# A change to a kernel

A Trainium2 kernel in Tile. Each change is traced through the code before it is run; then its result is given, and at the end why.

## The inputs

From the reference program:

~~~python
D_MODEL = 1024
BATCH = 1
SEQ = 512
DEPTH = 1
D_MIX = D_MODEL
D_PLE = 256
DA = D_MIX // 2
HA = 4
DA_V = DA // HA
DA_QK = DA_V // 2
DB = D_MIX - DA
HB = 16
DB_H = DB // HB
D_IN = 3 * DA + 3 * DB
GRID_W = 64
WIN_R = 8
WIN_C = 16
Q_COLS = 16
K_COLS = 32
ROPE_THETA = 10000.0
EPS = 1e-6
Q_BLOCK = 128
NEG = -1e30
N_GROUPS = 4
EXPERTS_PER_GROUP = 8
N_EXPERTS = N_GROUPS * EXPERTS_PER_GROUP
TOP_K = 2
D_EXPERT = 512
MOE_BLOCK = 128
DEPTH_2 = 2
CTX_LEN = 256
NORM_EPS = 1e-6
N_MIXERS = 2
GQA_HEADS = 16
GQA_KV_HEADS = 4
GQA_GROUP = GQA_HEADS // GQA_KV_HEADS
GQA_HEAD_DIM = 64
GQA_WIDTH = GQA_HEADS * GQA_HEAD_DIM
GQA_KV_WIDTH = GQA_KV_HEADS * GQA_HEAD_DIM
GQA_IN_COLS = 2 * GQA_KV_WIDTH + 2 * GQA_WIDTH
GQA_CTX_COLS = 2 * GQA_KV_WIDTH
MLA_HEADS = 16
MLA_NOPE = 64
MLA_ROPE = 32
MLA_V = 64
MLA_Q_LORA = 384
MLA_KV_LORA = 256
MLA_WIDTH = MLA_HEADS * MLA_V
MLA_CTX_COLS = MLA_KV_LORA + MLA_ROPE
MLA_IN_COLS = MLA_CTX_COLS + MLA_Q_LORA + MLA_WIDTH
def setup_inputs(seed=0):
    out = dict(first_inputs(seed))
    for name, value in second_inputs(seed + 1).items():
        if name != "x":
            out[name + "_2"] = value
    return out
def setup_inputs(seed=0):
    import zlib
    import numpy as np
    out = dict(_drawn_inputs(seed))
    spreads = {}
    factors = {'g_qa': 3.269,
     'g_ka': 3.58,
     'lam_k2': 8.0,
     'g_qb': 8.0,
     'g_kb': 8.0,
     'rpb': 2.919,
     'g_plg': 8.0,
     'g_ple': 6.802,
     'ctx_2': 7.205,
     'c_ctx_2': 2.834,
     'l0_b_mod_2': 8.0,
     'l0_norm_2': 8.0,
     'l0_q_norm_2': 8.0,
     'l0_k_norm_2': 8.0,
     'l1_b_mod_2': 8.0,
     'l1_norm_2': 8.0,
     'l1_kv_a_norm_2': 8.0,
     'l1_q_a_norm_2': 8.0,
     'l1_w_q_b_2': 4.831,
     'l1_q_norm_2': 8.0,
     'l1_k_nope_norm_2': 8.0,
     'l1_k_rope_norm_2': 8.0}
    for name, (base, spread) in spreads.items():
        noise = np.random.default_rng([zlib.crc32(name.encode()), seed]).standard_normal(out[name].shape)
        drawn = base * np.exp(spread * noise) if base else spread * noise
        out[name] = __import__('jax').numpy.asarray(drawn.astype(out[name].dtype))
    for name, factor in factors.items():
        out[name] = (out[name] * factor).astype(out[name].dtype)
    return out
~~~

## The kernel

This version passes the check below. Parts that the changes do not touch are left out, as marked.

~~~python
# ... lines 1 to 5 stand in the diff
from concourse.bass import ds
from concourse.masks import make_identity
from concourse._compat import with_exitstack
F32 = mybir.dt.float32
F32R = mybir.dt.float32r
BF16 = mybir.dt.bfloat16
I32 = mybir.dt.int32
U32 = mybir.dt.uint32
AF = mybir.ActivationFunctionType
OP = mybir.AluOpType
# ... lines 16 to 18 left out
P = 128
S = 512
NC4 = S // P
D = 1024
L = 256
E = 32
FE = 512
SLOT = 64
NBLK = 48
EPS = 1e-6
NEG = -1e30
PADV = 4096.0
# ... lines 31 to 37 stand in the diff
    def hi(self, k, c):
        return self.t[c][0][:, k]
    def lo(self, k, c):
        return self.t[c][1][:, k]
class ByFeat:
    def __init__(self, tiles, per):
        self.t, self.per = tiles, per
    def hik(self, k):
        return self.t[k // self.per][:, 0, k % self.per]
    def lok(self, k):
        return self.t[k // self.per][:, 1, k % self.per]
# ... lines 49 to 53 left out
def block_kernel(ctx: ExitStack, tc: tile.TileContext, I, out, dbg=None):
    nc = tc.nc
    dbg = dbg or (lambda name, ap: None)
    cst = ctx.enter_context(tc.tile_pool(name="cst", bufs=1))
# ... lines 58 to 60 left out
    dr = ctx.enter_context(tc.tile_pool(name="dr", bufs=1, space=DRAM))
# ... lines 62 to 65 left out
        def f(shape, dt=F32, name=p):
            return pool[p].tile(shape, dt, name=name, tag=p)
        return f
    XT, RAW, W, Y, K3, T2 = (allocator(p) for p in pool)
    def SM(shape, tag, dt=F32, bufs=2):
        return sm.tile(shape, dt, name=tag, tag=tag, bufs=bufs)
# ... lines 72 to 77 left out
    def TP(dt=F32):
        return (D1 if beside[0] else T1)(dt)
# ... lines 80 to 82 left out
    def row_bc(src, n, offset=0):
        return ap_of(src, offset, [[0, P], [1, n]])
    def load(dst, src):
        nc.sync.dma_start(dst, src)
    store = load
    def rows(c):
        return slice(c * P, (c + 1) * P)
    def mm(o, l, r, start, stop):
# ... lines 91 to 105 stand in the diff
        if n <= 4:
            nc.gpsimd.tensor_tensor(y, m, mhalf.to_broadcast([P, n]), op=OP.pow)
            return y
        nc.vector.tensor_scalar(y.bitcast(I32), m.bitcast(I32), 1, None, op0=OP.logical_shift_right)
        nc.vector.tensor_scalar(y.bitcast(I32), y.bitcast(I32), -1, 0x5F3759DF, op0=OP.mult, op1=OP.add)
        for _ in range(3):
            nc.vector.scalar_tensor_tensor(u, m, -0.5, y, op0=OP.mult, op1=OP.mult)
            nc.vector.tensor_mul(u, u, y)
# ... lines 114 to 121 stand in the diff
            while 2 * len(self.raw) < self.nk and n != 0:
                k0 = 2 * len(self.raw)
                kn = min(2, self.nk - k0)
                t = RAW([P, kn, self.ncol], name="raw")
                o = 0
                for c0, m in self.ranges:
                    load(t[:, :, o:o + m], self.view[:, k0:k0 + kn, c0:c0 + m])
                    o += m
                self.raw.append(t)
                n = n and n - 1
# ... lines 132 to 142 stand in the diff
        def chunk(self, c):
            o = self.ps()[:, :self.ncol]
            X, nk = self.X, self.nk
            for k in range(nk):
                hi, lo = (t[:, k % 2] for t in self.sp[k // 2])
                mm(o, X.hi(k, c), hi, k == 0, False)
                mm(o, X.hi(k, c), lo, False, False)
                mm(o, X.lo(k, c), hi, False, k == nk - 1)
            self.evac(c, o)
    lo_flip, lo_mod = [0], [4]
    def run_blocks(ds_, done=None, nxt=()):
        for _ in blocks(ds_, done, nxt):
            pass
    def blocks(ds_, done=None, nxt=()):
        q = list(ds_) + list(nxt)
        q[0].load().split()
        for i, d in enumerate(ds_):
            n = q[i + 1] if i + 1 < len(q) else None
            for c in range(d.ntc):
                if n is not None and c == max(0, d.ntc - 2):
                    n.load().split()
                d.chunk(c)
                yield
            if done:
                done(i)
                yield
    def run_groups(make, step=None):
# ... lines 170 to 175 stand in the diff
        def advance(lag):
            if len(late) - pos[0] > lag:
                late[pos[0]][0]()
# ... lines 179 to 194 left out
                def values(st=st, c=c, end=end if c == n - 1 else None):
                    st[2](c)
                    if end:
                        end()
# ... lines 199 to 227 left out
    def make_X(y, nk, dst=None):
        hi, lo = dst or (XT([P, nk, P], F32R, name=s) for s in ("Xhi", "Xlo"))
# ... lines 230 to 238 left out
    def make_Xs(ys, nk):
        per = 1024 // (nk * P)
        X = []
# ... lines 242 to 246 left out
    def row_norm(x, n):
        ssq = SM([P, 1], "ssq1", bufs=4)
        nc.scalar.activation(junk[:, :n], x, AF.Square, accum_out=ssq)
        return rsq(ssq, 1, 1.0 / n)
    def scaled(y, x, r, g):
        nc.vector.scalar_tensor_tensor(y, x, r, g, op0=OP.mult, op1=OP.mult)
# ... lines 253 to 263 left out
    def head_norm(dst, nh, d, view, finish, other=None, tag="pssq"):
        st = {}
        def evac(c, ps):
            if c == 0:
                st["ssq"] = SM([P, NC4, nh], tag + str(nh), bufs=2)
            st["n"] = c + 1
            pv, y = view(ps), dst(c)
            nc.scalar.copy(y, pv)
            if other:
                other(c, ps)
            sq = T2([P, nh, d], name="sq")
            nc.scalar.activation(sq, y, AF.Square)
            nc.vector.tensor_reduce(st["ssq"][:, c], sq, op=OP.add, axis=AX.X)
        def done():
            n = st["n"]
            r = rsq(st["ssq"][:, :n].rearrange("p c h -> p (c h)"), n * nh, 1.0 / d)
            r = r.rearrange("p (c h) -> p c h", c=n)
            for c in range(n):
                y = dst(c)
                nc.vector.tensor_tensor(y, y, r[:, c].unsqueeze(2).to_broadcast([P, nh, d]), op=OP.mult)
# ... lines 284 to 296 stand in the diff
    nc.vector.tensor_copy(identr, ident)
# ... lines 298 to 301 left out
    junk = cst.tile([P, D], BF16, name="junk")
# ... lines 303 to 306 left out
    h_d = dr.tile([S, D], F32, name="h_d")
    h3_d = dr.tile([S, D], F32, name="h3_d")
    x1_d = dr.tile([S, D], F32, name="x1_d")
# ... lines 310 to 314 left out
    def attn_pair(ntc, nk, prep, scores, v, gate, OT, k_out, lag):
        nkc, n = nk // P, ntc * P
        sums = SM([P, ntc, 2], "asum", bufs=3)
        po = []
        prs = {}
        def A(c):
            pr = []
            st = SM([P, 2], "ast", bufs=6)
            s2 = S2() if nk <= 512 else None
            for h in range(2):
                ps = s2[:, h, :nk] if nk <= 512 else S2().rearrange("p a k -> p (a k)")[:, 1024 - nk:]
                scores(h, c, ps)
                nc.vector.tensor_reduce(st[:, h:h + 1], ps, op=OP.max, axis=AX.X, negate=True)
                p = (W if nk > 512 else T2)([P, nk], name="pr")
# ... lines 329 to 334 stand in the diff
            PT = []
# ... lines 336 to 343 left out
        def values(c):
            if not po:
                po.append(D1())
            PT = prs.pop(c)
            for kc in range(nkc):
                for h in range(2):
                    mm(po[0][h * 64:(h + 1) * 64, c * P:(c + 1) * P], v(kc, h),
                       PT[(h * nkc + kc) // 8][:, (h * nkc + kc) % 8], kc == 0, kc == nkc - 1)
        def end():
# ... lines 353 to 355 left out
            gs = T2([P, ntc, 2, 64], name="gs")
            nc.gpsimd.tensor_tensor(gs, gate(), ri.unsqueeze(3).to_broadcast([P, ntc, 2, 64]), op=OP.mult)
# ... lines 358 to 368 stand in the diff
        nc.scalar.activation(th, ps, AF.Tanh, scale=0.5)
        nc.vector.scalar_tensor_tensor(o, th, 1.0, ps, op0=OP.add, op1=OP.mult)
# ... lines 371 to 409 stand in the diff
                    mm(ps[:, o:o + n], a[:, rows(c)], b[:, o:o + n], i == 0, i == len(ops) - 1)
        return f
    w0v = I["l0_w_in_2"].rearrange("(p c) n -> p c n", c=8)
# ... lines 413 to 453 left out
    def gqa_kv(X, ntc, yk, v, fin, ps=None):
        evac, done = head_norm(lambda c: yk[:, c], 4, 64, heads4(0, 256, 64), fin,
                               lambda c, ps: copy(v[:, c], ps[:, 256:]))
        return Dense(w0v, 8, [(0, 512)], X, ntc, evac, ps), done
    def gqa_group(X, ntc, hk, yq, sg, fin, ps=None):
        evac, done = head_norm(lambda c: yq[:, c], 4, 64, heads4(0, 256, 64), fin,
                               lambda c, ps: twice_silu(sg[:, c], ps[:, 256:], 256))
        return Dense(w0v, 8, [(512 + 256 * hk, 256), (1536 + 256 * hk, 256)], X, ntc, evac, ps), done
    def mla_in(X, ntc, ya, kr, kvg, krg, rk, ps=None):
        sq = SM([P, NC4, 2], "msq")
        def evac(c, ps):
            copy(ya[c], ps[:, :256])
            copy(kr[:, c], ps[:, 256:288])
            nc.scalar.activation(junk[:, :256], ya[c], AF.Square, accum_out=sq[:, c, 0:1])
            nc.scalar.activation(junk[:, :32], kr[:, c], AF.Square, accum_out=sq[:, c, 1:2])
        def done():
            rv = rsq(sq[:, :ntc, 0], ntc, 1.0 / 256)
            rr = rsq(sq[:, :ntc, 1], ntc, 1.0 / 32)
            for c in range(ntc):
                scaled(ya[c], ya[c], rv[:, c:c + 1], kvg)
                if rk is None:
                    scaled(kr[:, c], kr[:, c], rr[:, c:c + 1], krg)
                else:
                    nc.vector.tensor_scalar(kr[:, c], kr[:, c], rr[:, c:c + 1], None, op0=OP.mult)
                    rope(kr[:, c:c + 1], rk[:, 0, c], rk[:, 1, c], 8)
        return Dense(w1v, 8, [(0, 288)], X, ntc, evac, ps), done
    def mla_kv(X, ntc, hg, yk, v, gn, ps=None):
        def other(c, ps):
            copy(v[:, c].rearrange("p (h d) -> p h d", h=4), ps.rearrange("p (h d) -> p h d", h=4)[:, :, 64:])
        evac, done = head_norm(lambda c: yk[:, c], 4, 64, heads4(0, 512, 64),
                               lambda c, y: nc.gpsimd.tensor_tensor(y, y, bcast_h(gn, 4), op=OP.mult), other)
        return Dense(kvb_v, 2, [(hg * 512, 512)], X, ntc, evac, ps), done
    def router(lg, res):
        V = nc.vector
        room = [None, 1024]
        def new(shape, dt=F32):
# ... lines 490 to 510 left out
        V.tensor_scalar(tri, i128, pidx, None, op0=OP.is_gt)
# ... lines 512 to 514 left out
        V.tensor_scalar(half, pidx, 64.0, None, op0=OP.is_ge)
# ... lines 516 to 523 left out
        V.tensor_reduce(gm, gl, op=OP.max, axis=AX.X)
        V.tensor_tensor(gs, gl, b3(gm, [P, NC4, 4]), op=OP.subtract)
        nc.scalar.activation(ge, gs, AF.Exp)
        V.tensor_reduce(gsum, ge, op=OP.add, axis=AX.X)
        V.reciprocal(gate, gsum)
        V.tensor_tensor(gv, gl, b3(gm, [P, NC4, 4]), op=OP.is_equal)
        V.tensor_tensor(gv, gv, rev[:, None, :].to_broadcast([P, NC4, 4]), op=OP.mult)
        V.tensor_reduce(vm, gv, op=OP.max, axis=AX.X)
        V.tensor_tensor(oh, gv, b3(vm, [P, NC4, 4]), op=OP.is_equal)
        pr = new([P, NC4, 8, 4])
        sel = new([P, NC4, 8])
        V.tensor_tensor(pr, el, oh.unsqueeze(2).to_broadcast([P, NC4, 8, 4]), op=OP.mult)
        V.tensor_reduce(sel, pr, op=OP.add, axis=AX.X)
# ... lines 537 to 549 left out
        V.tensor_scalar(rd, e2, 1.0, None, op0=OP.add)
# ... lines 551 to 560 left out
        ps = S2()
# ... lines 562 to 568 left out
        V.tensor_reduce(pos, t, op=OP.add, axis=AX.X)
# ... lines 570 to 573 left out
        V.tensor_reduce(nblk, cm, op=OP.add, axis=AX.X)
        V.tensor_tensor_scan(inc, ones[:, :E], nblk, 0.0, OP.mult, OP.add)
        V.tensor_tensor(exc, inc, nblk, op=OP.subtract)
        V.tensor_tensor(t, OH, exc[:, None, :].to_broadcast([P, 8, E]), op=OP.mult)
        V.tensor_reduce(ovb, t, op=OP.add, axis=AX.X)
        cq = new([P, 8, 7])
        V.tensor_tensor(cq, b3(pos, [P, 8, 7]), thr[:, None, :].to_broadcast([P, 8, 7]), op=OP.is_ge)
        V.tensor_reduce(qv, cq, op=OP.add, axis=AX.X)
        V.scalar_tensor_tensor(sl, qv, -64.0, pos, op0=OP.mult, op1=OP.add)
        V.tensor_tensor(ovb, ovb, qv, op=OP.add)
        V.scalar_tensor_tensor(ovb, ovb, 31.0, exf, op0=OP.add, op1=OP.subtract)
        V.tensor_scalar(qv, qv, 0.0, None, op0=OP.is_gt)
        V.tensor_tensor(ovb, ovb, qv, op=OP.mult)
        V.tensor_tensor(col, exf, ovb, op=OP.add)
# ... lines 588 to 590 left out
        V.tensor_scalar(ch, ci, 1, None, op0=OP.logical_shift_right)
        V.tensor_scalar(cp, ci, 1, None, op0=OP.bitwise_and)
        V.tensor_copy(chf, ch)
        V.tensor_copy(cpf, cp)
        V.scalar_tensor_tensor(cpf, cpf, 64.0, sl, op0=OP.mult, op1=OP.add)
# ... lines 596 to 603 left out
        ps = S2()
# ... lines 605 to 608 left out
        gidx = cst.tile([P, NBLK // 2], I32, name="gidx")
# ... lines 610 to 616 left out
        V.tensor_tensor(a, a, b, op=OP.mult)
        V.tensor_tensor(a, a, i128[:, None, :E].to_broadcast([P, 16, E]), op=OP.mult)
        oe = new([P, 16])
        V.tensor_reduce(oe, a, op=OP.add, axis=AX.X)
# ... lines 621 to 625 left out
    def ctx_path(cx):
# ... lines 627 to 629 left out
        X = ByTok([ada_X(cx[c], A, Bs) for c in range(2)])
# ... lines 631 to 636 left out
        def gain(g):
# ... lines 638 to 645 stand in the diff
        for hk in range(4):
# ... lines 647 to 653 stand in the diff
                prep = split_stack(kS, [yk[:, :, hk]], 2, "k") if pr == 0 else []
                for h in range(2):
                    prep += split_stack(qS[h], [yq[:, :, 2 * pr + h]], 2, "q")
# ... lines 657 to 661 left out
        wov = I["l0_w_out_2"].rearrange("(c p) n -> p c n", p=P)
        for b in range(2):
            cols = slice(b * 512, (b + 1) * 512)
            def evac(c, ps):
# ... lines 666 to 672 stand in the diff
        X = ByTok([ada_X(cx[c], A, Bs) for c in range(2)])
        ya = [T2([P, 256], name="cya") for _ in range(2)]
# ... lines 675 to 687 stand in the diff
    krc = cst.tile([P, 2, 32], F32, name="krc")
    w_in_v = I["w_in"].rearrange("(p c) n -> p c n", c=8)
    xs = []
    gmix = None
    blk = [Dense(w_in_v, 8, [(b * 512, 512)]) for b in range(6)]
# ... lines 693 to 706 left out
    Xt = []
# ... lines 708 to 712 left out
    X = ByTok(Xt)
    for d in blk:
        d.X = X
# ... lines 716 to 739 left out
    def vh2(t, h):
        return t.rearrange("p c (h d) -> p c h d", h=h)
# ... lines 742 to 744 left out
        def fin(c, y_, rt=rt):
            rope(y_, rt[:, 0, c], rt[:, 1, c], 32)
        ev, dn = head_norm(lambda c, y=y: vh(y(c), 8), 8, 64, lambda ps: vh(ps, 8), fin)
        blk[i].evac = ev
        dones.append(dn)
    blk[2].evac = lambda c, ps: copy(va(c), ps)
# ... lines 751 to 760 left out
    OT = ByFeat([XT([P, 2, 1, 512], F32R, name="ot") for _ in range(8)], 1)
    def diff_head(h):
        st = [[], []]
        prep = []
        qt = W([P, 2, 512], F32R, name="dq")
        for m in range(2):
            kt = W([P, 2, 512], F32R, name="dk")
            for y, kind, o in ((yqa, "q", [qt[:, m]]), (yka, "k", [kt[:, 0], kt[:, 1]])):
                prep += split_stack(st[m], [vh2(t, 8)[:, :, 2 * h + m] for t in y.t], NC4, kind,
                                    K3 if kind == "k" else None, o)
        r1 = SM([P, NC4], "dr1", bufs=3)
        po, pms = [], {}
# ... lines 773 to 781 stand in the diff
            for m in range(2):
                nc.scalar.activation(pm[:, m], ps[:, m], AF.Exp, bias=t[:, 2 + m:3 + m],
                                     accum_out=t[:, 4 + m:5 + m])
            nc.vector.reciprocal(t[:, 6:7], t[:, 5:6])
            nc.vector.reciprocal(r1[:, c:c + 1], t[:, 4:5])
# ... lines 787 to 792 stand in the diff
            for kc in range(NC4):
                tr(ps2[:, rows(kc)], pm[:, 0, rows(kc)])
# ... lines 795 to 797 left out
        def values(c):
            if not po:
                po.append(D1())
            WT = pms.pop(c)
            for kc in range(NC4):
                mm(po[0][:, rows(c)], va(kc)[:, rows(h)], WT[:, kc], kc == 0, kc == NC4 - 1)
# ... lines 804 to 814 stand in the diff
            r = rsq(ssq, NC4, 1.0 / P)
            nc.vector.tensor_tensor(r, r, r1, op=OP.mult)
            pb = T1()
# ... lines 818 to 825 stand in the diff
                         lambda c, y: nc.gpsimd.tensor_tensor(y, y, bcast_h(gqk, 16), op=OP.mult))
    ev4, dn4 = head_norm(lambda c: vh(ykb(c), 16), 16, 32, lambda ps: vh(ps, 16), None)
# ... lines 828 to 831 left out
    blk[3].evac, blk[4].evac, blk[5].evac = ev3, ev4, vb_evac
# ... lines 833 to 846 left out
    def windows():
        for j in range(4):
# ... lines 849 to 851 left out
            vt.append(v)
    def nbr_group(g):
        if g == 0:
# ... lines 855 to 883 stand in the diff
            if bt not in bias:
# ... lines 885 to 899 left out
            for i in range(4):
                nc.scalar.activation(sc[:, i], sc[:, i], AF.Exp, bias=t[:, 1, i:i + 1], accum_out=t[:, 2, i:i + 1])
            nc.vector.reciprocal(t[:, 3], t[:, 2])
# ... lines 903 to 908 stand in the diff
            sc, rb = scs.pop(j)
            pT = W([P, 2, 4, P], name="npT")
            for kt in range(2):
# ... lines 912 to 919 left out
        def values(j):
            pT = scs.pop(j)
            for kt in range(2):
                for i in range(4):
                    hd = 4 * g + i
                    mm(po[0][32 * i:32 * i + 32, rows(j)], vt[j][:, kt, hd * 32:(hd + 1) * 32], pT[:, kt, i],
                       kt == 0, kt == 1)
        def end():
            o, rT = po
# ... lines 929 to 944 stand in the diff
    for _ in fill:
# ... lines 946 to 952 stand in the diff
    load(gffn, row_bc(I["g_ffn"], D))
    hx = []
    for c in range(NC4):
        hx.append(Y([P, D], name="hx"))
# ... lines 957 to 960 left out
    def wo_evac(b):
        cols = slice(b * 512, (b + 1) * 512)
        def f(c, ps):
# ... lines 964 to 978 left out
            pl = T1()
            for k in range(8):
# ... lines 981 to 987 stand in the diff
    dbg("wts", wts)
# ... lines 989 to 1004 stand in the diff
        for o, wt in ((0, w1t), (256, w3t)):
# ... lines 1006 to 1008 left out
        th = T2([P, 512], name="eth")
# ... lines 1010 to 1020 left out
        py = D1()
# ... lines 1022 to 1029 left out
    def rows_T(x):
        xT = Y([P, 8, P], name="exT")
        for k0 in (0, 4):
            ps = T1()
            for k in range(4):
                tr(ps[:, rows(k)], x[:, k0 + k::8])
            copy(xT[:, k0:k0 + 4], ps.rearrange("p (k s) -> p k s", k=4))
        return xT
    xg = [Y([P, D], name="xg") for _ in range(2)]
    for x in xg:
        nc.vector.memset(x, 0.0)
    def gather(x, idx):
        nc.gpsimd.indirect_dma_start(out=x, out_offset=None, in_=xn_d,
                                     in_offset=bass.IndirectOffsetOnAxis(ap=idx, axis=0),
                                     bounds_check=S - 1, oob_is_err=False)
    def overflow():
        n_over = nc.values_load(novf[0:1, 0:1], min_val=0, max_val=16)
        with tc.For_i(0, n_over, 1) as iv:
            ev = nc.sync.value_load(ovf_e[0:1, ds(iv, 1)], min_val=0, max_val=E - 1)
            class V:
                def __init__(self, ap, pat):
# ... lines 1051 to 1062 stand in the diff
        wpv = I["w_ple"].rearrange("(p c) n -> p c n", c=2)
        blks = [Dense(wpv, 2, [(b * 512, 512)]).load().split() for b in range(2)]
        gple = Y([P, D], name="gple")
        load(gple, row_bc(I["g_ple"], D))
        xp = []
        for c in range(NC4):
            x = T2([P, 256], name="px")
# ... lines 1070 to 1122 stand in the diff
            nc.vector.scalar_tensor_tensor(h, yk, wts[:, k, c:c + 1], h, op0=OP.mult, op1=OP.add)
        dbg(f"h2_{c}", h)
        r = row_norm(h, D)
# ... lines 1126 to 1134 stand in the diff
    def plg_evac(b):
        cols = slice(b * 512, (b + 1) * 512)
# ... lines 1137 to 1143 stand in the diff
                store(h3_d[rows(c), :], h2[c])
                Xt.append(ada_X(h2[c], A, Bs))
# ... lines 1146 to 1148 left out
    X = ByTok(Xt)
# ... lines 1150 to 1165 left out
    for hk in range(4):
# ... lines 1167 to 1170 left out
    wkv.X, wkv.evac = X, pieces[0][0].evac
# ... lines 1172 to 1174 left out
    OT = ByFeat([XT([P, 2, 1, 512], F32R, name="ot") for _ in range(8)], 1)
    wov = I["l0_w_out_2"].rearrange("(c p) n -> p c n", p=P)
    kS = {}
    def gqa_pair(hk, pr):
        yq, sg = qg[hk]
        qS = [[], []]
        prep = []
        if pr == 0:
            kS[hk] = []
            prep += split_stack(kS[hk], [ykc[:, :, hk], yk[:, :, hk]], 6, "k")
        for h in range(2):
            prep += split_stack(qS[h], [yq[:, :, 2 * pr + h]], NC4, "q")
        vf = v_of(vc, vx, hk)
        return attn_pair(NC4, 768, prep, qk_scores(qS, [kS[hk]] * 2, 768), lambda kc, h: vf(kc),
# ... lines 1189 to 1197 stand in the diff
            hx.append(Y([P, D], name="hx"))
            load(hx[c], src[rows(c), :])
        def evac(b):
            cols = slice(b * 512, (b + 1) * 512)
            def f(c, ps):
                t = T2([P, 512], name="gy")
                nc.vector.tensor_tensor(t, ps, G[:, cols], op=OP.mult)
# ... lines 1205 to 1211 stand in the diff
        if b:
            dbg(f"x1_{c}", x)
# ... lines 1214 to 1220 stand in the diff
    tabb = T2([P, 2, NC4, 32], name="tabb")
    load(tabb, I["tab_b"])
# ... lines 1223 to 1255 left out
    win.X, win.evac = X, b_in.evac
# ... lines 1257 to 1261 left out
    OT = ByFeat([XT([P, 2, 1, 512], F32R, name="ot") for _ in range(8)], 1)
# ... lines 1263 to 1265 left out
        blk, done = mla_kv(Xkv, NC4, hg, yk, vx, kgn)
        ykc = T2([P, 2, 4, 64], name="mykc")
        vc = T2([P, 2, 256], name="mvc")
        cols = slice(hg * 256, (hg + 1) * 256)
# ... lines 1270 to 1282 left out
    def mla_pair(hg, pr):
# ... lines 1284 to 1289 left out
        qS, kS, sg = [[], []], [[], []], []
# ... lines 1291 to 1296 left out
        prep = [stage]
# ... lines 1298 to 1304 left out
        return attn_pair(NC4, 768, prep, qk_scores(qS, kS, 768, kR[0]), lambda kc, h: vf[h](kc),
                         lambda: sg[0], OT, ko, LAG_M)
    grp[0] = mla_group(0)
# ... lines 1308 to 1323 stand in the diff
    def tables(seq, dim, pos):
# ... lines 1325 to 1383 left out
    I = {n: nc.dram_tensor("in_" + n, a.shape, mybir.dt.from_np(a.dtype), kind="ExternalInput").ap()
         for n, a in arrays.items()}
# ... lines 1386 to 1390 left out
~~~

## The check

Each version is built for the chip and then run in the instruction-level simulator with its race detector on. The run must end, and the outputs must be finite and agree with the reference within bounds. A version can fail by a data race, a semaphore race, a deadlock, NaN or inf, wrong values, a read of memory that it has not written, or a refusal by the build. The simulator fills memory that was never written with NaN and refuses most reads of bytes that still belong to an earlier tile. Tile gives a tile its slot at its first write; tiles of one tag take their slots in the order in which the code first writes them, while other ready work may be reordered; a deadlock over slots is found when the kernel is built. The race detector takes semaphore waits and drains, with what follows from them, as order. Queue order serves between TensorE's matmuls and transposes, except in the row-tile case below; on another engine it does not order a compute instruction's write after an earlier compute instruction's read, whatever the distance. It also counts as data races, when nothing orders them, two engines on one PSUM bank and 32-partition quadrant, reads included; two matmuls from different row tiles of one tiling mode into one bank and quadrant; and two Pool instructions in which different Q7 cores both read or both write the same 16 partitions, the cores being counted from each operand's start partition. A wait on an engine's compute instruction covers its earlier compute instructions. Most reads of SBUF or PSUM bytes last written under another tensor's name are refused, padding included.

## Change 1, to the kernel above

~~~diff
--- before.py
+++ after.py
@@ -1,5 +1,6 @@
 import math
 from contextlib import ExitStack
+from itertools import chain
 import concourse.bass as bass
 import concourse.tile as tile
 from concourse import mybir
@@ -31,7 +32,8 @@
 LAG_D, LAG_N, LAG_C, LAG_G, LAG_M = 2, 2, 1, 2, 1
 N_X, N_RAW, N_W, N_Y, N_K, N_2 = 8, 4, 11, 14, 6, 12
 PREP_LEAD = 2
-OVF_AT, CTX_RATE, MOD_EVERY = 2, 1, 1
+CTX_FROM = 1
+OVF_AT, CTX_RATE, MOD_EVERY = 2, 1.7, 1
 class ByTok:
     def __init__(self, tiles):
         self.t = tiles
@@ -91,15 +93,30 @@
         nc.tensor.matmul(o, l, r, start=start, stop=stop)
     def tr(o, x):
         nc.tensor.transpose(o, x, identr if x.dtype == F32R else ident)
-    flip = [0]
+    eng = {"act": nc.scalar, "dve": nc.vector, "pool": nc.gpsimd}
+    held = dict.fromkeys(eng, 0.0)
+    def busy(**us):
+        for e, t in us.items():
+            held[e] += t
+        top = max(held.values()) - 4.0
+        for e in held:
+            held[e] = max(held[e], top)
+    def share(**us):
+        e = min(us, key=lambda e: held[e] + us[e])
+        busy(**{e: us[e]})
+        return eng[e]
+    def kcols(ap):
+        return math.prod(ap.shape[1:]) / 1000
     def copy(o, i):
-        flip[0] += 1
-        if flip[0] % 2:
-            nc.scalar.copy(o, i)
-        else:
-            nc.vector.tensor_copy(o, i)
-    def sub_lo(lo, x, hi, eng=None):
-        (eng or nc.vector).tensor_tensor(lo, x, hi.bitcast(F32), op=OP.subtract)
+        e = share(act=0.06 + 0.83 * kcols(o), dve=0.07 + 1.04 * kcols(o))
+        (e.copy if e is nc.scalar else e.tensor_copy)(o, i)
+    def sub_lo(lo, x, hi):
+        nc.vector.tensor_tensor(lo, x, hi.bitcast(F32), op=OP.subtract)
+    def split2(hi, lo, x):
+        e = share(act=0.1 + 0.83 * kcols(hi), dve=0.07 + 0.8 * kcols(hi))
+        (e.copy if e is nc.scalar else e.tensor_copy)(hi, x)
+        e = share(dve=0.07 + 1.04 * kcols(hi), pool=0.1 + 2.3 * kcols(hi))
+        e.tensor_tensor(lo, x, hi.bitcast(F32), op=OP.subtract)
     def rsq(ssq, n, inv_n):
         m, y, u = (SM([P, n], t, bufs=3) for t in ("rs_m", "rs_y", "rs_u"))
         nc.vector.tensor_scalar(m, ssq, inv_n, EPS, op0=OP.mult, op1=OP.add)
@@ -114,8 +131,9 @@
             nc.vector.scalar_tensor_tensor(y, u, 1.5, y, op0=OP.add, op1=OP.mult)
         return y
     class Dense:
-        def __init__(self, view, nk, ranges, X=None, ntc=NC4, evac=None, ps=None):
+        def __init__(self, view, nk, ranges, X=None, ntc=NC4, evac=None, ps=None, place=(), inplace=False):
             self.view, self.nk, self.ranges, self.X, self.ntc, self.evac = view, nk, ranges, X, ntc, evac
+            self.place, self.inplace = list(place), inplace
             self.ncol = sum(n for _, n in ranges)
             self.raw, self.sp, self.ps = [], [], ps or D1
         def load(self, n=None):
@@ -132,11 +150,14 @@
             return self
         def split(self, n=None):
             while len(self.sp) < len(self.raw) and n != 0:
-                src = self.raw[len(self.sp)]
-                hi, lo = (W(list(src.shape), F32R, name=s) for s in ("whi", "wlo"))
+                src = self.raw[len(self.sp)].bitcast(F32)
+                hi, lo = (self.raw[len(self.sp)] if s == "wlo" and self.inplace else
+                          (self.place.pop(0) if self.place else W)(list(src.shape), F32R, name=s)
+                          for s in ("whi", "wlo"))
                 nc.scalar.copy(hi, src)
                 lo_flip[0] += 1
-                sub_lo(lo, src, hi, nc.vector if lo_flip[0] % lo_mod[0] == 0 else nc.gpsimd)
+                (nc.vector if lo_flip[0] % lo_mod[0] == 0 else nc.gpsimd).tensor_tensor(
+                    lo, src, hi.bitcast(F32), op=OP.subtract)
                 self.sp.append((hi, lo))
                 n = n and n - 1
             return self
@@ -170,6 +191,15 @@
         for _ in group_steps(make):
             if step:
                 step()
+    def split_late(d, units):
+        n = [0]
+        def step():
+            n[0] += 1
+            if n[0] == units - 5:
+                d.load()
+            if n[0] > units - 4:
+                d.split(1)
+        return step
     def group_steps(make):
         late = []
         pos = [0, 0]
@@ -284,13 +314,18 @@
                 if finish:
                     finish(c, y)
         return evac, done
-    def stack(dst, src, ntc):
+    def stack(dst, src, ntc, view=None):
         for c0 in range(0, ntc, 4):
             cn = min(4, ntc - c0)
             ps = TP(F32R)
             for c in range(cn):
-                tr(ps[:, c * P:(c + 1) * P], src(c0 + c))
-            copy(dst[:, c0 * P:(c0 + cn) * P], ps[:, :cn * P].bitcast(F32))
+                x = src(c0 + c)
+                tr(ps[:x.shape[1], c * P:(c + 1) * P], x)
+            ps = ps[:x.shape[1], :cn * P].bitcast(F32)
+            if view:
+                copy(*view(dst, ps))
+            else:
+                copy(dst[:, c0 * P:(c0 + cn) * P], ps)
     ident = cst.tile([P, P], F32, name="ident")
     make_identity(nc, ident)
     identr = cst.tile([P, P], F32R, name="identr")
@@ -329,6 +364,7 @@
                 nc.scalar.activation(p, ps, AF.Exp, bias=st[:, h:h + 1],
                                      accum_out=sums[:, c, h:h + 1])
                 pr.append(p)
+            busy(act=1.7 * nk / 768, dve=1.75 * nk / 768)
             prs[c] = pr
         def turn(c):
             pr = prs.pop(c)
@@ -358,11 +394,11 @@
             pg = T1()
             for c in range(ntc):
                 tr(pg[:, c * P:(c + 1) * P], gs[:, c].rearrange("p h d -> p (h d)"))
+            busy(pool=1.0, dve=0.8)
             g = T2([P, n], name="gT")
-            nc.scalar.copy(g, pg[:, :n])
+            copy(g, pg[:, :n])
             nc.vector.tensor_tensor(g, po[0][:, :n], g, op=OP.mult)
-            nc.scalar.copy(OT.hik(k_out), g)
-            sub_lo(OT.lok(k_out), g, OT.hik(k_out), nc.gpsimd)
+            split2(OT.hik(k_out), OT.lok(k_out), g)
         return prep, ntc, (A, turn, values), end, lag
     def twice_silu(o, ps, n):
         th = T2([P, n], name="th")
@@ -371,39 +407,37 @@
     def split_stack(dst, parts, ntc, dup, alloc=None, outs=None):
         alloc = alloc or (T2 if ntc <= 4 else K3)
         d = parts[0].shape[-1]
+        r = P // d - (d == 32)
         tiles = []
         def stage():
-            for _ in range(2 if dup == "k" and d == 64 else 1):
-                tiles.append(alloc([P, ntc, P // d, d], F32R, name="stg"))
+            tiles.append(alloc([P, ntc, r, d], F32R, name="stg"))
             o = 0
             for p in parts:
-                m = p.shape[1]
-                cs = slice(o, o + m)
-                o += m
-                r = P // d // 2
-                if dup == "k" and d == 64:
-                    hi, lo = tiles[0][:, cs], tiles[1][:, cs]
-                    r = 2
-                elif dup == "k":
-                    hi, lo = tiles[0][:, cs, 0::2], tiles[0][:, cs, 1::2]
-                else:
-                    hi, lo = tiles[0][:, cs, :r], tiles[0][:, cs, r:]
-                src = p.unsqueeze(2).to_broadcast([P, m, r, d])
-                nc.scalar.copy(hi, src)
-                sub_lo(lo, src, hi, nc.gpsimd)
+                split_rows(tiles[0][:, o:o + p.shape[1]], p, dup)
+                o += p.shape[1]
         def turn(i):
             def f():
                 s = outs[i] if outs else alloc([P, ntc * P], F32R, name="stk")
-                dst.append(s)
-                stack(s, lambda c: tiles[i][:, c].rearrange("p a d -> p (a d)"), ntc)
+                t = tiles[0].rearrange("p c a d -> p c (a d)")
+                n = 64 if i else r * d
+                dst.append(s[:n])
+                stack(s[:n], lambda c: t[:, c, r * d - n:], ntc)
             return f
         return [stage] + [turn(i) for i in range(2 if dup == "k" and d == 64 else 1)]
+    def split_rows(t, x, dup):
+        def at(i):
+            return t[:, :, i] if len(t.shape) == 4 else t[:, :, :, i]
+        hi, lo = (0, 1) if dup == "q" else (1, 0)
+        split2(at(hi), at(lo), x)
+        if t.shape[-2] == 3:
+            e = share(act=0.1 + 0.83 * kcols(x), dve=0.07 + 0.5 * kcols(x))
+            (e.copy if e is nc.scalar else e.tensor_copy)(at(2), at(hi).bitcast(F32))
     def segments(nk):
         return [(0, nk)] if nk <= 512 else [(0, nk - 512), (nk - 512, 512)]
     def qk_scores(q, k, nk, kr=None):
         def f(h, c, ps):
             for o, n in segments(nk):
-                ops = [(q[h][0], k[h][0]), (q[h][0], k[h][1])]
+                ops = [(q[h][0], k[h][0]), (q[h][0][:64], k[h][1])]
                 if kr is not None:
                     ops.append((q[h][1], kr))
                 for i, (a, b) in enumerate(ops):
@@ -638,8 +672,19 @@
             return lambda c, y: nc.gpsimd.tensor_tensor(y, y, bcast_h(g, 4), op=OP.mult)
         def ps():
             return S2()[:, 0]
+        def block(d, done=None):
+            d.inplace = True
+            d.load()
+            yield
+            d.split()
+            yield
+            for c in range(2):
+                d.chunk(c)
+            if done:
+                done()
+            yield
         blk, done = gqa_kv(X, 2, yk, vc, gain(kg), ps)
-        yield from blocks([blk], lambda i: done())
+        yield from block(blk, done)
         store(kv0_d[0].rearrange("(c p) n -> p c n", p=P), yk.rearrange("p c h d -> p c (h d)"))
         store(kv0_d[1].rearrange("(c p) n -> p c n", p=P), vc)
         OT = ByFeat([XT([P, 2, 2, L], F32R, name="cot") for _ in range(4)], 2)
@@ -647,7 +692,7 @@
             yq = T2([P, 2, 4, 64], name="cyq")
             sg = T2([P, 2, 256], name="csg")
             blk, done = gqa_group(X, 2, hk, yq, sg, gain(qg), ps)
-            yield from blocks([blk], lambda i: done())
+            yield from block(blk, done)
             kS = []
             def pair(pr):
                 qS = [[], []]
@@ -666,7 +711,7 @@
                 t = T2([P, 512], name="cy")
                 nc.vector.tensor_tensor(t, ps, G[:, cols], op=OP.mult)
                 nc.gpsimd.tensor_tensor(cx[c][:, cols], cx[c][:, cols], t, op=OP.add)
-            yield from blocks([Dense(wov, 8, [(b * 512, 512)], OT, 2, evac, ps)])
+            yield from block(Dense(wov, 8, [(b * 512, 512)], OT, 2, evac, ps))
         for c in range(2):
             dbg(f"ctx1_{c}", cx[c])
         A, Bs = mod_row(1, 1, 1), mod_row(1, 1, 0)
@@ -675,13 +720,13 @@
         g1 = Y([P, 896], name="g1")
         load(g1, row_bc(I["R3"], 896))
         blk, done = mla_in(X, 2, ya, krc, g1[:, 256:512], g1[:, 0:32], None, ps)
-        yield from blocks([blk], lambda i: done())
+        yield from block(blk, done)
         X2 = make_Xs(ya, 2)
         for hg in range(4):
             yk = T2([P, 2, 4, 64], name="cyk")
             vc = T2([P, 2, 256], name="cvc")
             blk, done = mla_kv(X2, 2, hg, yk, vc, g1[:, 192:256], ps)
-            yield from blocks([blk], lambda i: done())
+            yield from block(blk, done)
             for i, t in ((0, yk.rearrange("p c h d -> p c (h d)")), (1, vc)):
                 store(kvc_d[i].rearrange("(c p) n -> p c n", p=P)[:, :, hg * 256:(hg + 1) * 256], t)
             yield
@@ -773,9 +818,9 @@
         def A(c):
             ps = S2()
             for m in range(2):
-                q, kH, kL = st[m]
-                mm(ps[:, m], q[:, rows(c)], kH, True, False)
-                mm(ps[:, m], q[:, rows(c)], kL, False, True)
+                q, kS, kH = st[m]
+                mm(ps[:, m], q[:, rows(c)], kS, True, False)
+                mm(ps[:, m], q[:64, rows(c)], kH, False, True)
             t = SM([P, 8], "dst", bufs=4)
             nc.vector.tensor_reduce(t[:, 2:4], ps, op=OP.max, axis=AX.X, negate=True)
             pm = W([P, 2, 512], name="pm")
@@ -787,6 +832,7 @@
             nc.vector.scalar_tensor_tensor(t[:, 7:8], t[:, 6:7], t[:, 4:5], neglam, op0=OP.mult, op1=OP.mult)
             nc.vector.scalar_tensor_tensor(pm[:, 0], pm[:, 1], t[:, 7:8], pm[:, 0], op0=OP.mult, op1=OP.add)
             pms[c] = pm
+            busy(act=1.0, dve=2.1)
         def turn(c):
             pm = pms.pop(c)
             ps2 = T1()
@@ -804,11 +850,12 @@
         def end():
             o_sb = T2([P, 512], name="o_sb")
             o_sq = T2([P, 512], name="o_sq")
-            nc.scalar.copy(o_sb, po[0])
+            copy(o_sb, po[0])
             nc.scalar.activation(o_sq, o_sb, AF.Square)
             pq = T1()
             for c in range(NC4):
                 mm(pq[:, c:c + 1], o_sq[:, rows(c)], ones1, True, True)
+            busy(act=0.5, dve=1.2, pool=1.0)
             ssq = SM([P, NC4], "dssq")
             nc.vector.tensor_tensor(ssq, pq[:, :NC4], r1, op=OP.mult)
             nc.vector.tensor_tensor(ssq, ssq, r1, op=OP.mult)
@@ -818,8 +865,7 @@
             for c in range(NC4):
                 tr(pb[:, rows(c)], r[:, c:c + 1].to_broadcast([P, P]))
             nc.vector.scalar_tensor_tensor(o_sb, pb, gsub, o_sb, op0=OP.mult, op1=OP.mult)
-            nc.scalar.copy(OT.hik(h), o_sb)
-            sub_lo(OT.lok(h), o_sb, OT.hik(h), nc.gpsimd)
+            split2(OT.hik(h), OT.lok(h), o_sb)
         return prep, NC4, (A, turn, values), end, LAG_D
     yqb, ykb = two("yqb"), two("ykb")
     ev3, dn3 = head_norm(lambda c: vh(yqb(c), 16), 16, 32, lambda ps: vh(ps, 16),
@@ -855,29 +901,32 @@
             windows()
         prep = []
         sq_, sk_ = [[] for _ in range(4)], [[] for _ in range(4)]
-        mq, mk = ((W, W), (W, W), (W, W), (W, W))[g]
-        def turn_q(i, s_):
-            t = T2([P, NC4, 4, 32], F32R, name="nstg")
+        hs = slice(4 * g, 4 * g + 4)
+        tq, tk = [], []
+        def stage_of(y, u, to, dup):
             def stage():
-                hd = 4 * g + i
-                for u in range(2):
-                    cs = slice(2 * u, 2 * u + 2)
-                    sb = vh2(yqb.t[u], 16)[:, :, hd].unsqueeze(2).to_broadcast([P, 2, 2, 32])
-                    nc.scalar.copy(t[:, cs, 0:2], sb)
-                    sub_lo(t[:, cs, 2:4], sb, t[:, cs, 0:2], nc.gpsimd)
+                t = K3([P, 2, 4, 3, 32], F32R, name="nstg")
+                split_rows(t, y.t[u].rearrange("p c (h d) -> p c h d", h=16)[:, :, hs], dup)
+                to.append(t.rearrange("p c h a d -> p c h (a d)"))
+            return stage
+        def turn_of(i, to, dst, box, dup):
             def turn():
-                ps = TP(F32R)
-                for c in range(NC4):
-                    tr(ps[:, rows(c)], t[:, c].rearrange("p a d -> p (a d)"))
-                copy(s_.rearrange("p (j c r) -> p r j c", j=4, r=8),
-                     ps.bitcast(F32).rearrange("p (r j c) -> p r j c", r=8, j=4))
-                sq_[i].append(s_)
-            return [stage, turn]
+                if i % 2 == 0:
+                    box.append(W([P, 2, 512], F32R, name="n" + dup))
+                s = box[-1][:96, i % 2]
+                dst[i].append(s)
+                view = None
+                if dup == "q":
+                    def view(d, ps):
+                        return (d.rearrange("p (j c r) -> p r j c", j=4, r=8),
+                                ps.rearrange("p (r j c) -> p r j c", r=8, j=4))
+                stack(s, lambda c: to[c // 2][:, c % 2, i], NC4, view)
+            return turn
+        for u in range(2):
+            prep += [stage_of(yqb, u, tq, "q"), stage_of(ykb, u, tk, "k")]
+        bq, bk = [], []
         for i in range(4):
-            if i % 2 == 0:
-                qt, kt = mq([P, 2, 512], F32R, name="nq"), mk([P, 2, 512], F32R, name="nk")
-            prep += turn_q(i, qt[:, i % 2])
-            prep += split_stack(sk_[i], [vh2(t, 16)[:, :, 4 * g + i] for t in ykb.t], NC4, "k", K3, [kt[:, i % 2]])
+            prep += [turn_of(i, tq, sq_, bq, "q"), turn_of(i, tk, sk_, bk, "k")]
         po, scs, bias = [], {}, {}
         def A(j):
             bt = (0, 1, 1, 2)[j]
@@ -903,6 +952,7 @@
             rb = T2([P, 4, 32], name="rb")
             nc.gpsimd.tensor_copy(rb, t[:, 3].unsqueeze(2).to_broadcast([P, 4, 32]))
             scs[j] = sc, rb
+            busy(act=2.0, dve=1.6, pool=0.55)
         def turn(j):
             if not po:
                 po.extend((D1(), T2([P, 512], name="rT")))
@@ -929,16 +979,19 @@
             nc.vector.tensor_tensor(rT, o, rT, op=OP.mult)
             src = rT.rearrange("p (j c r) -> p r j c", j=4, r=8)
             hv = OT.hik(4 + g)
-            nc.scalar.copy(hv.rearrange("p (r j c) -> p r j c", r=8, j=4), src)
-            sub_lo(OT.lok(4 + g).rearrange("p (r j c) -> p r j c", r=8, j=4), src,
-                   hv.rearrange("p (r j c) -> p r j c", r=8, j=4))
+            lv = OT.lok(4 + g)
+            split2(*[v.rearrange("p (r j c) -> p r j c", r=8, j=4) for v in (hv, lv)], src)
         return prep, 4, (A, turn, values), end, LAG_N
     beside[0] = False
     fill, units = mods(), [0]
+    w_out_v = I["w_out"].rearrange("(c p) n -> p c n", p=P)
+    b_out = [Dense(w_out_v, 8, [(b * 512, 512)], OT, place=() if b else [Y] * 6) for b in range(2)]
+    late = split_late(b_out[0], 32)
     def mod_step():
         units[0] += 1
         if units[0] % MOD_EVERY == 0:
             next(fill, None)
+        late()
     run_groups([lambda h=h: diff_head(h) for h in range(4)] + [lambda g=g: nbr_group(g) for g in range(4)],
                mod_step)
     beside[0] = False
@@ -946,7 +999,6 @@
         pass
     for k in range(8):
         dbg(f"ot{k}", (OT.hik(k), OT.lok(k)))
-    w_out_v = I["w_out"].rearrange("(c p) n -> p c n", p=P)
     wr = Y([P, 8, 36], name="wr")
     load(wr, I["w_r"])
     gffn = Y([P, D], name="gffn")
@@ -981,7 +1033,9 @@
                 mm(pl[:, :36], xT[:, k], wr[:, k], k == 0, k == 7)
             nc.vector.tensor_copy(lg[:, c], pl[:, :36])
         return f
-    run_blocks([Dense(w_out_v, 8, [(b * 512, 512)], OT, evac=wo_evac(b)) for b in range(2)])
+    for b in range(2):
+        b_out[b].evac = wo_evac(b)
+    run_blocks(b_out)
     for _ in rout:
         pass
     wts, gidx, sidx, ovf_e, novf = res
@@ -989,16 +1043,13 @@
     w13 = [I[n].rearrange("e (p c) n -> e p c n", c=8) for n in ("w1", "w3")]
     w2v = I["w2"].rearrange("e (p c) n -> e p c n", c=4)
     cx = [Y([P, D], name="cx") for _ in range(2)]
-    def expert_weights(v1, v3, v2):
-        w = []
-        for v, n in ((v1, 2), (v3, 2), (v2, 1)):
-            ts = []
-            for i in range(4):
-                t = (Y if n == 1 else W)([P, n, 1024 // n], name="we")
-                load(t, v[:, n * i:n * i + n])
-                ts.append(t)
-            w.append(lambda k, ts=ts, n=n: ts[k // n][:, k % n])
-        return w
+    def matrix(v, n, place=()):
+        ts, place = [], list(place)
+        for i in range(4):
+            t = (place.pop(0) if place else Y if n == 1 else W)([P, n, 1024 // n], name="we")
+            load(t, v[:, n * i:n * i + n])
+            ts.append(t)
+        return lambda k: ts[k // n][:, k % n]
     def expert(w, xT, idx):
         w1t, w3t, w2t = w
         ps = D1()
@@ -1051,12 +1102,15 @@
                     self.v = ap[ds(ev, 1)].rearrange(pat)
                 def __getitem__(self, key):
                     return self.v[key]
-            w = expert_weights(*[V(a, "o p c n -> p (o c) n") for a in (w13[0], w13[1], w2v)])
+            w1e, w3e, w2e = [V(a, "o p c n -> p (o c) n") for a in (w13[0], w13[1], w2v)]
+            w = matrix(w1e, 2, [XT] * 4), matrix(w3e, 2, [XT] * 4), matrix(w2e, 1)
             ix = SM([P, 2], "oix", I32)
             nc.vector.tensor_copy(ix[:, 0:1], sidx[:, ds(iv + E, 1)])
             nc.vector.tensor_scalar(ix[:, 1:2], ix[:, 0:1], 1, S - 1, op0=OP.logical_shift_right, op1=OP.bitwise_and)
-            gather(xg[0], ix[:, 1:2])
-            xTo = rows_T(xg[0])
+            xo = Y([P, D], name="xo")
+            nc.vector.memset(xo, 0.0)
+            gather(xo, ix[:, 1:2])
+            xTo = rows_T(xo)
             for _ in expert(w, lambda k: xTo[:, k, 0:64], ix[:, 0:1]):
                 pass
     def ple():
@@ -1070,53 +1124,62 @@
             load(x, I["p"][rows(c), :])
             xp.append(x)
         Xp = make_Xs(xp, 2)
-        us = [Y([P, D], name="pu") for _ in range(NC4)]
-        yield us
-        for d in blks:
+        yield
+        for b, d in enumerate(blks):
             d.X = Xp
-        yield
+            d.evac = lambda c, ps, b=b: copy(us[c][b], ps)
         for c in range(NC4):
+            us.append([(K3 if c < 3 else T2)([P, 512], name="pu") for _ in range(2)])
+            ssq = SM([P, 2], "ussq")
             for b in range(2):
-                blks[b].evac = lambda c, ps: copy(us[c][:, b * 512:(b + 1) * 512], ps)
                 blks[b].chunk(c)
-            r = row_norm(us[c], D)
+                nc.scalar.activation(junk[:, :512], us[c][b], AF.Square, accum_out=ssq[:, b:b + 1])
+            nc.vector.tensor_tensor(ssq[:, 0:1], ssq[:, 0:1], ssq[:, 1:2], op=OP.add)
+            r = rsq(ssq[:, 0:1], 1, 1.0 / D)
             nc.vector.tensor_scalar(r, r, 0.5, None, op0=OP.mult)
-            scaled(us[c], us[c], r, gple)
-            dbg(f"u_{c}", us[c])
+            for b in range(2):
+                scaled(us[c][b], us[c][b], r, gple[:, b * 512:(b + 1) * 512])
             yield
-    filler = ctx_path(cx)
+    us = []
+    filler = chain(ctx_path(cx), ple())
     last = None
+    first = [[matrix(w13[0][0], 2), matrix(w13[1][0], 2), matrix(w2v[0], 1)],
+             [matrix(w13[0][1], 2, [RAW] * 4), matrix(w13[1][1], 2, [W] * 3 + [Y])]]
+    gather(xg[0], gidx[:, 0:1])
+    overflow()
     for e in range(E):
-        if e == OVF_AT:
-            for _ in last:
-                pass
-            last = None
-            overflow()
-        w = expert_weights(w13[0][e], w13[1][e], w2v[e])
+        if e < 2:
+            w = first[e]
+            if e:
+                w.append(matrix(w2v[e], 1))
+        else:
+            w = matrix(w13[0][e], 2), matrix(w13[1][e], 2), matrix(w2v[e], 1)
         if e % 2 == 0:
             x = xg[(e // 2) % 2]
-            gather(x, gidx[:, e // 2:e // 2 + 1])
+            if e:
+                gather(x, gidx[:, e // 2:e // 2 + 1])
             xT = rows_T(x)
+        if e == E - 1:
+            gplg = Y([P, D], name="gplg")
+            load(gplg, row_bc(I["g_plg"], D))
+            h2 = [Y([P, D], name="h2") for _ in range(NC4)]
+            for c in range(NC4):
+                load(h2[c], h_d[rows(c), :])
         cur = expert(w, lambda k, xT=xT, e=e: xT[:, k, (e % 2) * 64:(e % 2) * 64 + 64], sidx[:, e:e + 1])
         next(cur)
         for _ in last or ():
             pass
         last = cur
-        for _ in range(CTX_RATE):
+        for _ in range(int((e + 1 - CTX_FROM) * CTX_RATE) - int((e - CTX_FROM) * CTX_RATE) if e >= CTX_FROM else 0):
             next(filler, None)
     for _ in last:
         pass
     for _ in filler:
         pass
     w_plg_v = I["w_plg"].rearrange("(p c) n -> p c n", c=8)
-    pl = ple()
-    us = next(pl)
-    gplg = Y([P, D], name="gplg")
-    load(gplg, row_bc(I["g_plg"], D))
-    h2, Xt = [], []
+    Xt = []
     for c in range(NC4):
-        h = Y([P, D], name="h2")
-        load(h, h_d[rows(c), :])
+        h = h2[c]
         for k in range(2):
             yk = Y([P, D], name="yk")
             load(yk, y_d[(k * S + c * P) * 2:(k * S + (c + 1) * P) * 2, :].rearrange("(p g) n -> p (g n)", g=2))
@@ -1126,9 +1189,6 @@
         x = Y([P, D], name="xp")
         scaled(x, h, r, gplg)
         Xt.append(make_X(x, 8))
-        h2.append(h)
-    for _ in pl:
-        pass
     X = ByTok(Xt)
     A, Bs = mod_row(0, 0, 1), mod_row(0, 0, 0)
     Xt = []
@@ -1137,7 +1197,7 @@
         def f(c, ps):
             th = T2([P, 512], name="pth")
             nc.scalar.activation(th, ps, AF.Tanh, scale=0.5)
-            nc.vector.scalar_tensor_tensor(th, th, 1.0, us[c][:, cols], op0=OP.add, op1=OP.mult)
+            nc.vector.scalar_tensor_tensor(th, th, 1.0, us[c][b], op0=OP.add, op1=OP.mult)
             nc.vector.tensor_tensor(h2[c][:, cols], h2[c][:, cols], th, op=OP.add)
             if b:
                 dbg(f"h3_{c}", h2[c])
@@ -1189,9 +1249,10 @@
                          lambda: sg[:, :, pr * P:(pr + 1) * P].rearrange("p c (h d) -> p c h d", h=2), OT, 2 * hk + pr,
                          LAG_G)
     beside[0] = True
-    run_groups([lambda hk=hk, pr=pr: gqa_pair(hk, pr) for hk in range(4) for pr in range(2)])
+    b_out = [Dense(wov, 8, [(b * 512, 512)], OT, place=() if b else [Y] * 8) for b in range(2)]
+    run_groups([lambda hk=hk, pr=pr: gqa_pair(hk, pr) for hk in range(4) for pr in range(2)], split_late(b_out[0], 32))
     beside[0] = False
-    def residual(l, src, w, fin, nxt=()):
+    def residual(l, src, bs, fin, nxt=()):
         G = mod_row(l, 0, 2)
         hx = []
         for c in range(NC4):
@@ -1205,7 +1266,9 @@
                 (nc.vector if b else nc.gpsimd).tensor_tensor(hx[c][:, cols], hx[c][:, cols], t, op=OP.add)
                 fin(c, hx[c], cols, b)
             return f
-        run_blocks([Dense(w, 8, [(b * 512, 512)], OT, evac=evac(b)) for b in range(2)], None, nxt)
+        for b in range(2):
+            bs[b].evac = evac(b)
+        run_blocks(bs, None, nxt)
     A, Bs = mod_row(1, 0, 1), mod_row(1, 0, 0)
     Xt = []
     def fin0(c, x, cols, b):
@@ -1214,7 +1277,7 @@
             store(x1_d[rows(c), :], x)
             Xt.append(ada_X(x, A, Bs))
     win = Dense(w1v, 8, [(0, 288)])
-    residual(0, h3_d, wov, fin0, [win])
+    residual(0, h3_d, b_out, fin0, [win])
     X = ByTok(Xt)
     R3 = Y([P, 896], name="R3")
     load(R3, row_bc(I["R3"], 896))
@@ -1308,16 +1371,20 @@
     for _ in grp[0][1]:
         pass
     cur = [0, 0]
+    wov1 = I["l1_w_out_2"].rearrange("(c p) n -> p c n", p=P)
+    b_out = [Dense(wov1, 8, [(b * 512, 512)], OT, place=() if b else [Y] * 8) for b in range(2)]
+    late = split_late(b_out[0], 32)
     def mla_step():
         g = 1 + cur[0] // 8
         cur[0] += 1
         if g < 4 and grp[g]:
             for _ in range(2):
                 next(grp[g][1], None)
+        late()
     run_groups([lambda hg=hg, pr=pr: mla_pair(hg, pr) for hg in range(4) for pr in range(2)], mla_step)
     def fin1(c, x, cols, b):
         store(out[rows(c), cols], x[:, cols])
-    residual(1, x1_d, I["l1_w_out_2"].rearrange("(c p) n -> p c n", p=P), fin1)
+    residual(1, x1_d, b_out, fin1)
 def shape_constants():
     import numpy as np
     f = np.float32
~~~

### Trace

1. Hunks in order.
 - Import of `chain`; new `CTX_FROM`, `CTX_RATE`.
 - `share`/`busy` choose engines at build time. `copy` picks ACT or DVE; `split2` picks ACT/DVE for hi and DVE/Pool for lo.
 - `Dense` gains `place` (other pools for whi/wlo) and `inplace` (wlo becomes the raw tile).
 - `split_late`: early load and split of the output projection.
 - `stack` takes partial-height operands and a view.
 - `split_stack`, `split_rows`, `qk_scores`: new head layouts.
 - `ctx_path` gets its own `block`, which sets `inplace`.
 - `diff_head` and `nbr_group` use the new layouts.
 - `b_out` objects with Y places for three projections.
 - `matrix` replaces `expert_weights`; overflow moves before the expert loop; `ple` is chained after `ctx_path`; `us` moves to K3/T2; gplg and h2 load at e = 31.

2. Does the d = 64 algebra hold? `r = P // d - (d == 32)` gives 2. For q, `(hi, lo) = (0, 1)`, so rows are [qh, ql]. For k, `(1, 0)`, so rows are [kl, kh]. Turn 0 has n = 128 and gives qh·kl + ql·kh. Turn 1 has n = 64 and takes `t[:, c, 64:]`, that is kh, into `s[:64]`. The second op is `q[h][0][:64]` against `k[h][1]`, giving qh·kh. Three products, contraction 128 and then 64, both from partition 0. `diff_head` unpacks `q, kS, kH` in the same order. Closed.

3. Does d = 32 hold? r = 3. Block 2 receives hi: q is [qh, ql, qh] and k is [kl, kh, kh], contraction 96, the same three products. For `nbr_group`, t is [P,2,4,3,32]; `at(i)` is `t[:, :, :, i]`, shape [P,2,4,32], equal to `y.t[u]...[:, :, hs]`. `turn_of` reads `to[c // 2][:, c % 2, i]`, width 96, for c = 0..3. All three blocks are written before the read, since the four stages precede the eight turns in `prep`. Partitions 96..127 of `box` are neither written nor read. A K3 tile needs 768·4 = 3072 B, the same as the 6·128 column stacks already placed there. Closed.

4. Can a chosen engine touch PSUM illegally? Of the engines that `share` picks, only `split2` may get Pool, and its operands are `g`, `o_sb`, `rT` (T2 tiles), y tiles, `krc`, `krx` and SBUF destinations. `copy` offers only ACT and DVE, so PSUM sources such as `pg` and `po[0]` stay legal. The Trainium skill's PSUM page says GpSimd cannot touch PSUM; no such operand appears. Closed.

5. `stack`: `tr(ps[:x.shape[1], ...], x)` with x [128, 64] or [128, 96] writes 64 or 96 PSUM partitions, and the copy reads `ps[:x.shape[1], :cn * P]`, the same rows. No unwritten row is read.

6. `split_late(b_out[0], 32)`: load at step 27; `split(1)` at 29, 30, 31, 32. In the first use `[Y] * 6` covers three pairs and the fourth pair falls to W. `blocks` then calls `q[0].load().split()`, whose `while` conditions are already false. Four RAW slots hold the four raws and free at the splits, before `b_out[1].load()`. For GQA, eight Y plus A, Bs, G and hx can exceed 14, if `mod_row` uses Y. The last hx would then wait for the block-0 weights, which chunk 3 releases on PE without needing that hx. No cycle follows from the printed lines.

7. Overflow before the loop. Y at that point: xg 2, w2 of expert 0 4, one Y of `first[1]`, in the loop w2e 4, xo, xTo: 13 of 14. `cx` is declared but no printed line writes it before `ctx_path`, which starts at e = 1. W: 8 + 3 = 11 of 11. XT: 8 of 8. RAW: 4 of 4. These fit, subject to Y tiles in unseen lines of `expert`. `xo` is memset before its gather, and the `bitwise_and` with `S - 1` keeps the gather index in range.

8. `ple`: `us[c]` is filled for c = 0..2 in K3 (6 of 6) and c = 3 in T2. `d.evac` binds b and reads `us[c][b]` after the append. `us = []` is bound before the generator first runs. `ssq` columns 0 and 1 are both written before the add. At e = 31 the h2 loads can wait on expert 30's w2, which frees when `last` runs on PE; that does not depend on h2. Closed.

9. Now `inplace`. What dtype is the lo operand? `load` has `t = RAW([P, kn, self.ncol], name="raw")`, and the allocator is `def f(shape, dt=F32, name=p)`. The raw tile is therefore F32. It must be, since HWDGE loads it: the Trainium skill's DMA page says a float32r destination always casts, and casting is SWDGE only.

10. In `split` with `inplace`, the lo entry is `self.raw[len(self.sp)]` itself, the F32 tile; only hi comes from `W(list(src.shape), F32R, name=s)`. The added `.bitcast(F32)` is on `src`, where it changes nothing, and no line views the lo as F32R. `self.sp.append((hi, lo))` stores an F32R/F32 pair.

11. Does a later line repair the dtype? `chunk` does `hi, lo = (t[:, k % 2] for t in self.sp[k // 2])` and then `mm(o, X.hi(k, c), lo, False, False)`. `mm` is exactly `nc.tensor.matmul(o, l, r, start=start, stop=stop)`. `X.hi` comes from `XT([P, nk, P], F32R, name=s)` in `make_X`, and `ctx_path`'s `cot` is F32R as well. The matmul therefore has an F32R stationary operand and an F32 moving operand.

12. Is this path reached? `block(d, done)` sets `d.inplace = True` before `d.load()` and `d.split()`, and `yield from block(blk, done)` serves the first context projection. The filler is always drained, so every build issues it.

13. Is a mixed pair legal? The kernel keeps the two dtypes apart elsewhere: `tr` chooses `identr if x.dtype == F32R else ident`, and ordinary wlo tiles are explicitly F32R. The Trainium skill does not say whether TensorE accepts one fp32 and one fp32r operand. The explicit matching indicates a builder check on a matmul whose operands are not both of one 4-byte mode. Were it accepted, the data would still be right: lo is x minus hi, written in place element by element.

14. Other faults: none found in layouts, slots or read-before-write. The riskiest access is the second read of the raw tile as matmul weights, at `mm(o, X.hi(k, c), lo, ...)`. Its ordering is clean, because the split writes it in the same tile, but its dtype is F32 against F32R. The forecast is a refusal at build of that matmul; the remaining doubt is the unseen builder rule.

Verdict before the run: the build refuses it (chance of passing: 30 in 100).

### Result

The version was refused by the build.

~~~text
AssertionError: matmul: lhsT has dtype dt.float32r and rhs dt.float32; when either input is float32 or float32r both must have the same dtype (the compiler back end fails NEFF generation with NCC_IBIR034 "Mixing of 32-bit and non-32-bit Matmult inputs not supported"); tensor_copy one operand into a tile of the other's dtype
  line 687, in ctx_path: yield from block(blk, done)
  line 682, in block: d.chunk(c)
  line 170, in chunk: mm(o, X.hi(k, c), lo, False, False)
  line 93, in mm: nc.tensor.matmul(o, l, r, start=start, stop=stop)
~~~

## Trying a fix

Steps 9 to 11 found this: the message's rhs, dt.float32, is the in-place `lo` over the F32 raw tile, and its lhsT, dt.float32r, is `X.hi(k, c)`. A repair must give that `lo` an F32R view in `split`, for its write and its matmul read alike.

~~~diff
--- before.py
+++ after.py
@@ -152,5 +152,5 @@
             while len(self.sp) < len(self.raw) and n != 0:
                 src = self.raw[len(self.sp)].bitcast(F32)
-                hi, lo = (self.raw[len(self.sp)] if s == "wlo" and self.inplace else
+                hi, lo = (self.raw[len(self.sp)].bitcast(F32R) if s == "wlo" and self.inplace else
                           (self.place.pop(0) if self.place else W)(list(src.shape), F32R, name=s)
                           for s in ("whi", "wlo"))
~~~

The subtraction now writes `lo` as F32R and `chunk` reads that same view, so both matmul operands match; the load and `src` stay F32, so no DMA casts. No tile is added and slot lifetimes stay as they were. The remaining risks are a rule about views of an F32 tile, and a slot deadlock or race that the early refusal hid, since four raw tiles now live until the chunks. Neither seems likely. Chance of passing: 83 in 100.

The patched version was refused by the build.

~~~text
DOES NOT COMPILE: [INTERNAL_ERROR] [NCC_INLA001] Unhandled exception with message: === BIR verification failed ===
Reason: Instruction output is consumed by FP32r matmult I-4574 but is not rounded to FP32r
Instruction: I-4454
Opcode: DMACopy
Instruction Source: (DMACopy: I-4454)Source Kernel "kernel:"File "kernel.py",line 88
Output index: 0
Argument AP:
Access Pattern: [[1024,128],[512,2],[1,512]]
Offset: 0
Memory Location: {raw_4453}@SB<0,58848>(128x4096)#Internal DebugInfo: <raw_4453||[128, 2, 512]>
[cut]
~~~

### A second try, on top of the first

The first fault is gone: the operands of the matmul now match. The first patch fell short, and a rule that the dtype refusal hid now shows. The message, cut at its end, names DMACopy I-4454 from line 88 into `raw_4453`, [128, 2, 512], whose output FP32r matmult I-4574 consumes unrounded. The later subtraction rounds, but it writes the same memory location, which keeps its F32 DMA as a writer. The Trainium skill's DMA page makes a float32r destination a cast, off the HWDGE queue, and a rounded `raw` would lose the bits that `lo` carries. So `lo` needs its own F32R tile, and `W` supplies it. The eight `W` tiles of a block must then not stay held across a `yield`: with eight expert tiles they exceed 11.

~~~diff
--- before.py
+++ after.py
@@ -152,6 +152,5 @@
             while len(self.sp) < len(self.raw) and n != 0:
                 src = self.raw[len(self.sp)].bitcast(F32)
-                hi, lo = (self.raw[len(self.sp)].bitcast(F32R) if s == "wlo" and self.inplace else
-                          (self.place.pop(0) if self.place else W)(list(src.shape), F32R, name=s)
+                hi, lo = ((self.place.pop(0) if self.place else W)(list(src.shape), F32R, name=s)
                           for s in ("whi", "wlo"))
                 nc.scalar.copy(hi, src)
@@ -674,9 +673,8 @@
             return S2()[:, 0]
         def block(d, done=None):
-            d.inplace = True
             d.load()
             yield
+            yield
             d.split()
-            yield
             for c in range(2):
                 d.chunk(c)
~~~

No matmul reads a tile that a DMA wrote in F32 and an F32R view overwrote, so this refusal should go. Split and chunks now share one step, so each block's eight `W` tiles are released before the next expert's eight are asked for, and three yields per block keep the pacing, so `ple` starts no earlier. What remains is a deadlock elsewhere, for example the four `W` tiles of `ple` beside an expert's eight, or a race. Chance of passing: 77 in 100.

The patched version passed the check.

The run confirms that an F32R tile of its own for `lo` satisfies the build and the simulator; the patched version was not run on a chip. The patch cures the fault and gives up the in-place lo, leaving `inplace` unused. "must then not stay held" is unproven: `blocks` held eight across a `yield` before the change. Not every block holds eight: `mla_kv` has `nk` 2, so two.

## Why change 1 failed

The build's own messages supply both rules. The first is that a matmul's two inputs share one dtype once either is float32 or float32r. The second is that a `DMACopy` from a kernel input, like the one named here, has to round its output to FP32r if an FP32r matmul consumes it. The F32 load that filled the raw tile does not, and the verifier still named it although the subtraction overwrote the tile through an F32R view.

Before the change both rules were met by the allocation of `whi` and `wlo` as separate F32R tiles from `W`: only the copy and the subtraction wrote them, and the raw tile was no matmul operand.

On a chip. The build refuses this version, so no program exists and nothing reaches a chip.

The trace in hindsight. Step 10 decided it, and steps 11 and 12 hold as well. The first result settles the doubt of step 13 about a mixed pair: the builder's rule was inferred there from `identr if x.dtype == F32R else ident` and from explicit F32R tiles, and that guess proved right. The trace did not foresee the second rule, which refuses the raw tile even under a matching view. Steps 6 and 7 rested partly on left-out lines (`mod_row`, the rest of `expert`). The first refusal came while `ctx_path` was being traced, too early to test those; the patched version keeps these placements and passed.

To carry over. When a change reuses a load tile as a matmul operand, compare its allocated dtype with the other operand's at the `matmul` call, and look at every writer of the tile: a bitcast on the source view does not change the tile, the builder refuses float32 against float32r, and here an F32R view over the raw tile did not help while its F32 load still wrote it.
